# A change to a kernel

A Trainium2 kernel in raw Bass. Each change is traced through the code before it is run; then its result is given, and at the end why.

## The inputs

From the reference program:

~~~python
D_MODEL = 1024
BATCH = 1
SEQ = 512
DEPTH = 1
CHUNK = 64
QBLOCK = 128
PEER_BLOCK = 128
D_MIX = D_MODEL
SSD_WIDTH = D_MIX // 2
SSD_HEAD_DIM = 64
SSD_HEADS = SSD_WIDTH // SSD_HEAD_DIM
SSD_GROUPS = 2
SSD_HPG = SSD_HEADS // SSD_GROUPS
SSD_STATE = 128
SSD_CONV = 4
SSD_CONV_CH = SSD_WIDTH + 2 * SSD_GROUPS * SSD_STATE
DIFF_WIDTH = D_MIX - SSD_WIDTH
DIFF_HEAD_DIM = 64
DIFF_HEADS = DIFF_WIDTH // (2 * DIFF_HEAD_DIM)
ROPE_THETA = 10000.0
IN_WIDTH = SSD_WIDTH + SSD_CONV_CH + SSD_HEADS + 3 * DIFF_WIDTH
PEER_HEADS = 8
PEER_NKEYS = 128
PEER_EXPERTS = PEER_NKEYS * PEER_NKEYS
PEER_TOPK = 16
PEER_QDIM = 256
PEER_HALF = PEER_QDIM // 2
PLE_DIM = 256
EPS = 1e-6
kernel_name = "hybrid_ssd_diffattn_peer_block"
~~~

The reference program's inputs, by name, type and shape:

~~~text
x: float32 [1, 512, 1024]
p: float32 [1, 1, 512, 256]
positions: int32 [1, 512]
norm_mix_g: float32 [1, 1024]
w_in: float32 [1, 1024, 3080]
conv_w: float32 [1, 4, 1024]
conv_b: float32 [1, 1024]
dt_bias: float32 [1, 8]
a_log: float32 [1, 8]
d_skip: float32 [1, 8]
ssd_norm_g: float32 [1, 512]
q_norm_g: float32 [1, 64]
k_norm_g: float32 [1, 64]
lam_vecs: float32 [1, 4, 64]
diff_norm_g: float32 [1, 128]
w_out: float32 [1, 1024, 1024]
norm_ffn_g: float32 [1, 1024]
peer_wq: float32 [1, 1024, 2048]
peer_k1: float32 [1, 128, 128]
peer_k2: float32 [1, 128, 128]
peer_u: float32 [1, 16384, 1024]
peer_v: float32 [1, 16384, 1024]
ple_proj: float32 [1, 256, 1024]
ple_norm_g: float32 [1, 1024]
ple_gate_norm_g: float32 [1, 1024]
ple_gate_w: float32 [1, 1024, 1024]
~~~

## The kernel

This version passes the check below. Parts that the changes do not touch are left out, as marked.

~~~python
import collections
import functools
import math
from contextlib import ExitStack
import numpy as np
import concourse.bass as bass
from concourse import mybir
F32 = mybir.dt.float32
F32R = mybir.dt.float32r
I32 = mybir.dt.int32
BF16 = mybir.dt.bfloat16
U32 = mybir.dt.uint32
# ... lines 13 to 15 left out
P = 128
T = 512
D = 1024
TB = T // P
DC = D // P
HD = 64
SSD_H, SSD_G, SSD_N, SSD_W = 8, 2, 128, 512
HPG = SSD_H // SSD_G
TAPS = 4
DIFF_H = 4
CHUNK = 64
XBC_C = 1024 // P
PH, NK, TOPK = 8, 128, 16
LISTS = 2 * PH
# ... lines 30 to 49 left out
K_END = 736
# ... lines 51 to 53 left out
C_END = 64
UR = 4
# ... lines 56 to 58 left out
KB = 1024
# ... lines 60 to 64 left out
DT = T - P
# ... lines 66 to 68 left out
XT = 16
XG = P // XT
XK = PAIRS // XG
DS = DT - XT
# ... lines 73 to 79 left out
        self.eng, self.sem, self.count, self.last = eng, sem, {}, None
# ... lines 81 to 84 left out
        self.last = (sem, n)
# ... lines 86 to 100 left out
class Weights:
    WIDTH = 256
    PIECE = 2
    def __init__(self, sb, new_sem, tag, count, raw=None, hi=None, lo=None, first_in_pieces=False):
        self.count, self.pieces = count, DC // self.PIECE if first_in_pieces else 1
        ring = lambda name, dtype: [t[:, i, :, :] for t in [sb(f"{tag}_w_{name}", [P, 2, DC, self.WIDTH], dtype)] for i in range(2)]
        self.raw = raw or ring("raw", F32)
        self.hi = hi or ring("hi", F32R)
        self.lo = lo or ring("lo", F32R)
        self.loaded, self.hi_ready, self.lo_ready = (
            [new_sem(f"{tag}_w_{n}{i}") for i in range(2)] for n in ("loaded", "hi_ready", "lo_ready"))
# ... lines 112 to 123 left out
    def cut_first(self, pool):
        for k in range(self.pieces):
            cs = slice(k * self.PIECE, (k + 1) * self.PIECE)
            pool.wait_ge(self.piece_loaded[k], 16)
            pool.tensor_scalar(self.hi[0][:, cs, :], self.raw[0][:, cs, :], 1.0, 1.0, ALU.mult, ALU.mult).then_inc(self.hi_ready[0], 1)
            pool.wait_ge(self.hi_ready[0], k + 1)
            pool.tensor_tensor(self.lo[0][:, cs, :], self.raw[0][:, cs, :], self.hi[0][:, cs, :].bitcast(F32), ALU.subtract)\
                .then_inc(self.lo_ready[0], 1)
    def load(self, sp, n, src):
        if n >= 2:
            sp.wait_ge(self.lo_ready[n % 2], self.cuts(n - 2))
        sp.dma_start(self.raw[n % 2], src.rearrange("p (c n) -> p c n", c=DC)).then_inc(self.loaded[n % 2], 16)
    def cut_one(self, pool, n):
# ... lines 137 to 140 left out
        pool.tensor_scalar(self.hi[s], self.raw[s], 1.0, 1.0, ALU.mult, ALU.mult).then_inc(self.hi_ready[s], 1)
        pool.wait_ge(self.hi_ready[s], self.cuts(n))
        pool.tensor_tensor(self.lo[s], self.raw[s], self.hi[s].bitcast(F32), ALU.subtract).then_inc(self.lo_ready[s], 1)
# ... lines 144 to 148 left out
    def ready(self, pe, n):
        pe.wait_ge(self.lo_ready[n % 2], self.cuts(n))
        return self.hi[n % 2], self.lo[n % 2]
# ... lines 152 to 162 left out
        last = pe.matmul(out, left(1, d), right(0, d), start=False, stop=closes and final, skip_group_check=shared_bank)
    return last
def turn_blocks(pe, bank, name, made, per_block, src, ident):
    outs = {}
    def turn(t, c):
        if c not in outs:
            outs[c] = bank.take(pe, name, c)
# ... lines 170 to 182 left out
def mixer_tiles():
    out = []
    def add(name, ready, value, ring):
        out.append((name, ready, value, ring))
# ... lines 187 to 230 left out
            add(("csb", t, g), "decay_ready", 2 * t + g + 1, AHEAD_BANKS)
    scan_ahead(0)
    add(("cb", 0), "m_ready", 2, CB_BANK)
    scan_ahead(1)
    for t in range(TB):
        if t + 1 < TB:
            add(("cb", t + 1), "m_ready", 2 * t + 4, CB_BANK)
        add(("y", t), "y_added", t + 1, Y_BANK)
        if t:
            add(("yo", t), "y_ready", t, YO_BANK)
        if t < TB - 1:
            add(("st", t), "state_ready", t + 1, STATE_BANK)
        if t == 0:
            for k in range(Z_EARLY, TB):
                add(("z", TB + k), "z_copied", TB + k - Z_EARLY + 1, AHEAD_BANKS)
        if t + 2 < TB:
            scan_ahead(t + 2)
    for c in range(DC // 2):
        add(("yTs", c), "nT_ready", DC + DC // 2 + c + 1, (4, 5, 6, 7))
    for t in range(TB):
        add(("h", t), "h_ready", t + 1, (t,))
    for t in range(TB):
        add(("h", TB + t), "h_ready", TB + t + 1, FROM_FOUR)
    for c in range(DC):
        add(("hnT", c), "hn_ready", c + 1, FROM_FOUR)
    for f in range(LISTS):
# ... lines 257 to 263 stand in the diff
        self.index, self.place, self.before = {}, {}, {}
        turn, last = collections.Counter(), {}
        for n, (name, ready, value, ring) in enumerate(tiles):
            b = ring[turn[ring] % len(ring)]
            turn[ring] += 1
            self.index[name], self.place[name], self.before[name] = n, b, last.get(b)
            last[b] = (ready, value)
    def end(self, *name):
        return self.done, self.index[name] + 1 - self.skip
    def at(self, *name):
        return self.psum[:, self.place[name], :]
    def take(self, pe, *name):
        if self.before[name]:
            s, v = self.before[name]
            pe.wait_ge(self.sems[s], v)
        return self.at(*name)
    def filled(self, eng, *name):
        eng.wait_ge(self.done, self.index[name] + 1 - self.skip)
        return self.at(*name)
def mixer_and_retrieval(nc, shared, io, h_dram, e_dram, hx_dram):
    h = shared["h"]
    con, cols = shared["con"], shared["cols"]
    hn_hi, hn_lo, scores, hn_at = (shared[k] for k in ("hn_hi", "hn_lo", "scores", "hn_at"))
    hn = (hn_hi, hn_lo)
    N_XBC = 6
    N_PLE = N_XBC + XBC_C // 2
    N_Z = N_PLE + 1
    N_OUT = N_Z + 2
    N_Q = N_OUT + 4
    new_sem = Semaphores(nc)
    with ExitStack() as ctx:
        sb = lambda n, s, d=F32: ctx.enter_context(nc.sbuf_tensor(n, s, d))
        names = ["high_ready", "nT_ready", "x_again", "wdt_hi_ready", "wdt_lo_ready", "conv_done", "dtT_ready", "dtraw_done", "v_ready", "z_copied", "z_ready", "qkT_ready", "xs_ready",
                 "btok_ready", "ncs_ready", "decay_ready", "m_ready", "y_ready", "state_ready", "probs_ready",
                 "attnT_ready", "o_ready", "h_ready", "const_loaded", "dtw_loaded", "pe_tile", "act_line",
                 "dve_line", "sumsq_ready", "root_ready", "xn_ready", "sine_asked", "sine_ready",
                 "qksq_ready", "qksum_ready", "qkroot_ready", "qk_ready", "xbc_ready", "abs_ready", "edt_ready",
                 "dt_asked", "lam_asked", "lam_exp", "xdt_ready", "ecs_ready", "attn_ready", "bias_ready",
                 "fin_sq", "fin_root", "mix_ready", "aexp_ready", "alog_go",
                 "hsq_ready", "hsum_ready", "hroot_ready", "hxn_ready", "hhigh_ready", "hn_ready", "qT_ready", "scores_ready",
                 "k_loaded", "gain_loaded", "h_stored", "row_ready", "late_stored", "con_loaded", "cols_loaded", "p_loaded", "pThi_ready", "pT_ready", "e_ready", "e_stored",
                 "scan_ready", "eps_set", "ssd_sums", "ssd_root", "o_squared", "e_sums", "e_root", "mask_set", "attn_summed", "gated", "y_added"]
        sem = {n: new_sem("m_" + n) for n in names}
        x_loaded = [new_sem(f"m_x_loaded{t}") for t in range(TB)]
        psum = ctx.enter_context(nc.psum_tensor("m_psum", [P, 8, 512], F32))
        bank = Banks(psum, mixer_tiles(), sem, sem["pe_tile"])
        ring_at = nc.sbuf_base
        weights = Weights(sb, new_sem, "m", N_Q + LISTS // 2, first_in_pieces=True)
# ... lines 312 to 318 stand in the diff
                              + [(sem["attn_summed"], TB), bank.end("h", TB - 1)]
                              + [(sem["attn_summed"], 2 * TB), bank.end("h", 2 * TB - 1)]
                              + [bank.end("pq", 2 * n + 1) for n in range(LISTS // 2)])
        wdt_at = nc.sbuf_base
        wdt = sb("m_wdt", [P, DC, SSD_H])
        ident16 = nc.alloc_sbuf_tensor_at("m_ident16", [P, P], BF16, offset=wdt_at)
        neg16 = nc.alloc_sbuf_tensor_at("m_neg16", [P, P], BF16, offset=nc.sbuf_base)
        wdt_hi = sb("m_wdt_hi", [P, DC, SSD_H], F32R)
        wdt_lo = sb("m_wdt_lo", [P, DC, SSD_H], F32R)
        rows = sb("m_rows", [P, R_END])
        qx_at = nc.sbuf_base
        nT_hi = sb("m_nT_hi", [P, DC, T], F32R)
        nT_lo = sb("m_nT_lo", [P, DC, T], F32R)
        nT = (nT_hi, nT_lo)
        qx = nc.alloc_sbuf_tensor_at("r_qx", [P, LISTS, T], F32, offset=qx_at)
        mix = h
        at = lambda n, s, kb, d=F32: nc.alloc_sbuf_tensor_at(n, s, d, offset=hn_at + kb * KB)
        zs = at("m_zs", [P, TB, SSD_W], 0)
        v = at("m_v", [P, TB, 512], 8)
        xs = at("m_xs", [P, TB, SSD_W], 16)
        btok = at("m_btok", [P, TB, SSD_G * SSD_N], 24)
        tab = at("m_tab", [P, 4, TB, 2, HD // 2], 28)
        xbcT = at("m_xbcT", [P, XBC_C, T], 32)
        qkT = at("m_qkT", [P, 2 * DIFF_H, T], 48)
        e = at("e_raw", [P, TB, D], 16)
        pin = at("e_p", [P, TB, PLE], 0)
        yd = [at(f"m_yd_{part}", [P, DC // 2, T], 48 + 8 * i, F32R) for i, part in enumerate(("hi", "lo"))]
# ... lines 346 to 354 left out
        pT_hi = nc.alloc_sbuf_tensor_at("e_pT_hi", [P, PC, T], F32R, offset=pT_at)
# ... lines 356 to 361 left out
        pT_lo = nc.alloc_sbuf_tensor_at("e_pT_lo", [P, PC, T], F32R, offset=dec_at)
# ... lines 363 to 387 left out
        qT = lambda hh: qkT[:, hh, :]
        kT = lambda hh: qkT[:, DIFF_H + hh, :]
        units = [(b, hh) for b in range(TB) for hh in range(DIFF_H)]
        block = ctx.enter_context(nc.Block())
        @block.sync
        def _(sp):
# ... lines 394 to 430 left out
            for n in range(2, LISTS // 2):
                weights.load(sp, N_Q + n, io["w_q"][n])
            for n in range(N_Q + LISTS // 2 - 2, N_Q + LISTS // 2):
                sp.wait_ge(weights.lo_ready[n % 2], weights.cuts(n))
                for s in (2 * (n % 2), 2 * (n % 2) + 1):
                    sp.dma_start(u_raw[:, s, :], io["u_t"][s]).then_inc(tile_loaded[s], 16)
            sp.wait_ge(sem["h_stored"], 16 * TB)
            sp.wait_ge(sem["row_ready"], 2)
            sp.dma_start(hx_dram, xn(TB - 1)[P - XT:P, :]).then_inc(sem["late_stored"], 16)
            sp.wait_ge(sem["late_stored"], 16)
        @block.gpsimd
        def _(pool):
# ... lines 443 to 448 left out
            for n in range(2, N_Q + LISTS // 2):
# ... lines 450 to 452 left out
            for s in range(U_FIRST):
                pool.wait_ge(hi_ready[s], 1)
                pool.tensor_tensor(u_lo[:, s, :], u_raw[:, s, :], u_hi[:, s, :].bitcast(F32), ALU.subtract).then_inc(lo_ready[s], 1)
        @block.tensor
        def _(pe):
# ... lines 458 to 461 left out
            def project(n, name, half, t, made=None, cut_in=None, part=None):
                w = (weights.hi[0], weights.lo[0]) if cut_in else weights.ready(pe, n)
                out = (bank.at if part else functools.partial(bank.take, pe))(name, half * TB + t)[:, 0:256]
# ... lines 465 to 469 left out
            for n in range(N_XBC):
                if n == 4:
                    pe.wait_ge(sem["wdt_lo_ready"], 1)
                    out = bank.take(pe, "dtT", 0)
                    wd = (wdt_hi, wdt_lo)
                    tile_done(product(pe, out[0:SSD_H, :], lambda part, d: wd[part][:, d, :], lambda part, d: nT[part][:, d, :]))
                for t in range(TB):
                    project(n, "qkv"[n // 2], n % 2, t, made=(sem["nT_ready"], 0) if n == t == 0 else None,
                            cut_in=weights.lo_ready[0] if n == t == 0 else None)
                    if n == 4 and t == 1:
                        pe.wait_ge(sem["dtT_ready"], 1)
                        out = bank.take(pe, "dt", 0)
# ... lines 482 to 485 left out
            for i in range(2 * DIFF_H):
                out = bank.take(pe, "qkT", i)
                which, hh = i // DIFF_H, i % DIFF_H
                for b in range(TB):
                    last = pe.transpose(out[:, b * P:(b + 1) * P], qn[:, b, which, hh * P:(hh + 1) * P], ident)
                tile_done(last)
            pe.wait_ge(sem["p_loaded"], 16)
            for c in range(PC):
                out = bank.take(pe, "pT", c)
# ... lines 495 to 497 left out
            def score_unit(i):
                b, hh = units[i]
                kend = (b + 1) * P
                pair = [bank.take(pe, "s", i, c) for c in range(2)]
                for c in range(2):
                    rowsl = slice(c * HD, (c + 1) * HD)
                    tile_done(pe.matmul(pair[c][:, 0:kend], qT(hh)[rowsl, b * P:kend], kT(hh)[rowsl, 0:kend], start=True, stop=True))
            def layer_input(j):
# ... lines 506 to 508 left out
                out = bank.take(pe, "e", j)
# ... lines 510 to 515 left out
            def scan_input(c, part):
                w = weights.ready(pe, N_XBC + c // 2)
                out = bank.at("xbc", c) if part else bank.take(pe, "xbc", c)
# ... lines 519 to 533 left out
            for i in range(len(units) + 2):
# ... lines 535 to 538 left out
                if 0 <= i - 1 < len(units):
                    b, hh = units[i - 1]
                    pe.wait_ge(sem["attn_ready"], i)
                    out = bank.take(pe, "aT", i - 1)
# ... lines 543 to 545 left out
                if 0 <= i - 2:
                    b, hh = units[i - 2]
                    pe.wait_ge(sem["attnT_ready"], i - 1)
                    out = bank.take(pe, "o", i - 2)
                    for kb in range(b + 1):
                        last = pe.matmul(out[:, 0:P], attnT[:, i % 2, kb, :], v[:, kb, hh * P:(hh + 1) * P], start=(kb == 0), stop=(kb == b))
# ... lines 552 to 555 left out
            def turn_outputs(name, c0, made, per_block):
                outs = [bank.take(pe, name, c) for c in range(DC // 2)]
# ... lines 558 to 563 left out
            def attn_sums(half, t):
                w = wide(weights.ready(pe, N_OUT + 2 * half))
                out = bank.take(pe, "h", half * TB + t)
# ... lines 567 to 579 left out
            def scan_ahead(t):
                tok = slice(t * P, (t + 1) * P)
                out = bank.take(pe, "xsT", t)
# ... lines 583 to 585 left out
                out = bank.take(pe, "bc", t)
# ... lines 587 to 589 left out
                for g in range(SSD_G):
                    out = bank.take(pe, "csb", t, g)
# ... lines 592 to 597 left out
            def state_products(t):
                tok = slice(t * P, (t + 1) * P)
                out = bank.take(pe, "cb", t)
# ... lines 601 to 603 left out
            def scan_block(t):
# ... lines 605 to 607 left out
                out = bank.take(pe, "y", t)
                for hh in range(SSD_H):
                    last = pe.matmul(out[:, hh * HD:(hh + 1) * HD], Mt[t % 2][:, hh, :], xdt[t % 2][:, hh * HD:(hh + 1) * HD], start=True, stop=True)
                tile_done(last)
                if t:
                    pe.wait_ge(sem["state_ready"], t)
                    out = bank.take(pe, "yo", t)
# ... lines 615 to 617 left out
                if t < TB - 1:
                    pe.wait_ge(sem["btok_ready"], t + 1)
                    pe.wait_ge(sem["xdt_ready"], 2 * t + 2)
                    out = bank.take(pe, "st", t)
# ... lines 622 to 634 left out
                        project(N_Z + 1, "z", 1, k)
                if t + 2 < TB:
                    scan_ahead(t + 2)
                if t == TB - 2:
                    attn_sums(0, 1)
            attn_sums(0, 2)
            turn_outputs("yTs", 0, sem["scan_ready"], SSD_G)
            attn_sums(0, 3)
            for t in range(TB):
                scan_sums(0, t)
            for t in range(TB):
                attn_sums(1, t)
            for t in range(TB):
                scan_sums(1, t)
            turn_blocks(pe, bank, "hnT", sem["hxn_ready"], 1, lambda t, c: xn(t)[:, c * P:(c + 1) * P], ident)
            for f in range(LISTS):
                w = weights.ready(pe, N_Q + f // 2)
                out = bank.take(pe, "pq", f)
                tile_done(product(pe, out, lambda part, d: w[part][:, d, (f % 2) * P:(f % 2 + 1) * P], lambda part, d: hn[part][:, d, :],
                                  made=(sem["hn_ready"], 0) if f == 0 else None))
            pe.wait_ge(sem["k_loaded"], 16)
            pe.wait_ge(sem["qT_ready"], LISTS)
            for i in range(TB * LISTS // 4):
                t, f0 = i // 4, (i % 4) * 4
                out = bank.take(pe, "ps", i)
# ... lines 660 to 665 stand in the diff
            act.wait_ge(sem["eps_set"], 2)
            me.did(act.activation(small[:, 58:59], eps, ACT.Sqrt))
            for t in range(TB):
                act.wait_ge(x_loaded[t], 16)
                me.did(act.activation(mix[:, t, :], x_in[:, t, :], ACT.Square, accum_out=col(ss, t)), sem["sumsq_ready"])
                me.settle()
                me.did(act.activation(col(root, t), col(ss, t), ACT.Sqrt, scale=1.0 / D, bias=eps), sem["root_ready"])
            act.wait_ge(sem["cols_loaded"], 16)
            for c in range(DC):
                src = bank.filled(act, "xT", c)
                me.did(act.activation(nT_hi[:, c, :], src, ACT.Copy, scale=col(cols, C_MIX + c)), sem["high_ready"])
            act.wait_ge(sem["sine_asked"], 1)
            me.did(act.activation(ang[:, 3, :, :], ang[:, 0, :, :], ACT.Sin, scale=0.5), sem["sine_ready"])
            me.did(act.activation(ang[:, 4, :, :], ang[:, 0, :, :], ACT.Sin), sem["sine_ready"])
            for i in range(4 * TB):
                src = bank.filled(act, "qk"[i // (2 * TB)], i % (2 * TB))[:, 0:256]
                if i:
                    act.wait_ge(sem["qksum_ready"], i)
                me.did(act.activation(sqj[:, 0:256], src, ACT.Square), sem["qksq_ready"])
                act.wait_ge(sem["qksum_ready"], i + 1)
                me.did(act.activation(qks[:, 1, i, :], qks[:, 2, i, :], ACT.Sqrt, scale=1.0 / HD, bias=eps), sem["qkroot_ready"])
            me.did(act.copy(dtT, bank.filled(act, "dtT", 0)[0:SSD_H, :]), sem["dtT_ready"])
            act.wait_ge(sem["const_loaded"], 32)
            me.did(act.activation(a_rate, rows[:, R_ALOG:R_ALOG + 8], ACT.Exp), sem["aexp_ready"])
            act.wait_ge(sem["lam_asked"], 1)
# ... lines 691 to 712 left out
            for i in range(len(units) + 2):
                if i < len(units):
                    b, hh = units[i]
# ... lines 716 to 728 left out
                if 0 <= i - 1 < len(units):
                    b, hh = units[i - 1]
# ... lines 731 to 735 left out
                if 0 <= i - 2:
                    b, hh = units[i - 2]
                    src = bank.filled(act, "o", i - 2)
                    me.did(act.activation(qn[:, b, 0, hh * P:(hh + 1) * P], src[:, 0:P], ACT.Copy, scale=red[:, (i - 2) % 8, 6:7]), sem["o_ready"])
# ... lines 740 to 758 left out
            def decays(t):
# ... lines 760 to 768 left out
                for g in range(SSD_G):
# ... lines 770 to 773 left out
                    for r in range(HPG):
                        hh = g * HPG + r
                        me.did(act.activation(decs[t % 2][:, g, r, :], src[:, r * P:(r + 1) * P], ACT.Exp, bias=dts[:, X_NCS, t, hh:hh + 1]))
# ... lines 777 to 813 left out
            for c in range(DC):
                src = bank.filled(act, "hnT", c)
                me.did(act.activation(hn_hi[:, c, :], src, ACT.Copy, scale=col(cols, C_FFN + c)), sem["hhigh_ready"])
            weights.unused(act, N_Q - 1)
            for f in range(LISTS):
                src = bank.filled(act, "pq", f)
                me.did(act.copy(qx[:, f, :], src), sem["qT_ready"])
            for s in range(U_FIRST):
                act.wait_ge(tile_loaded[s], 16)
                act.copy(u_hi[:, s, :], u_raw[:, s, :]).then_inc(hi_ready[s], 1)
        @block.vector
        def _(dve):
# ... lines 826 to 887 left out
            DT = lambda i: dts[:, i, :, :]
# ... lines 889 to 914 left out
            def convolve(c):
# ... lines 916 to 918 left out
                for k in (2, 1, 0):
                    s = 3 - k
                    step(dve.scalar_tensor_tensor(xbcT[:, c, s:T], src[:, 0:T - s], tap(k), xbcT[:, c, s:T], ALU.mult, ALU.add),
                         sem["conv_done"] if k == 0 else None)
            def find_maxima(i):
                b, hh = units[i]
# ... lines 925 to 931 left out
            def combine(i):
                b, hh = units[i]
# ... lines 934 to 951 left out
            for t in range(TB):
                for hh in range(DIFF_H):
                    me.did(dve.scalar_tensor_tensor(mix[:, t, SSD_W + hh * P:SSD_W + (hh + 1) * P], qn[:, t, 0, hh * P:(hh + 1) * P],
                                                    col(rstdq, 8 + DIFF_H * t + hh), rows[:, R_DG:R_DG + P], ALU.mult, ALU.mult),
                           sem["mix_ready"] if hh == DIFF_H - 1 else None)
# ... lines 957 to 1017 left out
            me.did(dve.reciprocal(shared["e_rstd"][:, 0:TB], rootq[:, 24:28]))
# ... lines 1019 to 1029 left out
                        me.did(dve.tensor_scalar(xn(t), h[:, t, :], hst[:, 3, t:t + 1], None, ALU.mult), sem["hxn_ready"])
            dve.wait_ge(sem["e_stored"], 16 * TB)
            for c in range(DC):
                dve.wait_ge(sem["hhigh_ready"], c + 1)
                me.did(dve.scalar_tensor_tensor(hn_lo[:, c, :], bank.at("hnT", c), col(cols, C_FFN + c), hn_hi[:, c, :].bitcast(F32),
                                                ALU.mult, ALU.subtract), sem["hn_ready"])
            dve.wait_ge(sem["gain_loaded"], 16)
            dve.wait_ge(sem["h_stored"], 16 * TB)
            me.did(dve.tensor_tensor(h[:, TB - 1, :], xn(0), gain, ALU.mult), sem["row_ready"])
            dve.wait_ge(sem["pe_tile"], bank.index[("hnT", DC - 1)] + 1)
            me.did(dve.tensor_tensor(xn(TB - 1), xn(TB - 1), gain, ALU.mult), sem["row_ready"])
            for i in range(TB * LISTS // 4):
                src = bank.filled(dve, "ps", i)
                me.did(dve.tensor_copy(scores[:, i // 4, (i % 4) * 4:(i % 4) * 4 + 4, :], src.rearrange("p (l k) -> p l k", k=NK)),
                       sem["scores_ready"])
    new_sem.free()
def experts_and_embedding(nc, new_sem, shared, io, act_dram, gate_dram, h_dram, e_dram, hx_dram, xi_dram, xa_dram, out):
    con, hn_hi, hn_lo, scores, h = (shared[k] for k in ("con", "hn_hi", "hn_lo", "scores", "h"))
    hn_row = h[:, TB - 1, :]
    OPS = 5 * LISTS + 3 + 2 * len(BLOCKS) + 5 * PH + 2 + 6 + 4
    n_steps = NK
    turns = n_steps // UR
    n_body = DT // (8 * STEP_TOK)
    LOOP_C = LOOP_A + 8 * n_body
    OUTS = 2 * (TB - 1)
    with ExitStack() as ctx:
# ... lines 1056 to 1063 stand in the diff
        rows_known, dots_ready, w0_gelu = S("rows_known"), S("dots_ready"), S("w0_gelu")
        dve_line, hn_copied = S("dve_line"), S("hn_copied")
        ones_set, hx_loaded, x_known, x_stored, x_loaded = (S(n) for n in ("ones_set", "hx_loaded", "x_known", "x_stored", "x_loaded"))
        x_gelu, xa_stored, xa_back, x_weighted = (S(n) for n in ("x_gelu", "xa_stored", "xa_back", "x_weighted"))
        exp_ready, found_ready, all_turned, ids_ready = (S(n) for n in ("exp_ready", "found_ready", "all_turned", "ids_ready"))
        in_loaded, wg_ready, whi_ready, wlo_ready = (ring(n, 2) for n in ("in_loaded", "wg_ready", "whi_ready", "wlo_ready"))
        vrow_loaded, vrow_added = ring("vrow_loaded", UR), ring("vrow_added", UR)
        h0_loaded, h_loaded, h_added = S("h0_loaded"), S("h_loaded"), S("h_added")
        psum = ctx.enter_context(nc.psum_tensor("s_psum", [P, 8, 512], F32))
        psU = psum[:, 0:2, 0:DT]
        psG = psum[:, 2:4, :].rearrange("p a (n k) -> p a n k", k=P)
        hn_dot = psum[:, 4:6, :].rearrange("p a n -> p (a n)")
        turned = [psum[:, bank, 0:DT] for bank in (2, 6, 3)]
        iota_ps = psum[:, 6, DT:512]
        outs = [psum[:, o, :] for o in (2, 3, 6, 7, 0, 1)]
        raw_at = nc.sbuf_base
        lo_at = raw_at + 2 * UR * D * 4
        sb("s_tiles", [P, 3 * UR * D])
        raw, hi, lo = (shared[k] for k in ("raw", "hi", "lo"))
        assert raw_at == shared["ring_at"]
        more_at = nc.sbuf_base
        more_row = sb("s_more_row", [P, 1, D])
        acts = sb("s_acts", [P, UR, DT])
        w_at = nc.sbuf_base
        w_hi = sb("s_whi", [P, 2, UR, DT], F32R)
        w_lo = sb("s_wlo", [P, 2, UR, DT], F32R)
        late_rows = nc.alloc_sbuf_tensor_at("s_late_rows", [P, U_RING - TB, D], F32, offset=w_at + UR * DT * 4)
        hn_x = nc.alloc_sbuf_tensor_at("s_hn_x", [P, D], F32, offset=w_at)
        x_ids = nc.alloc_sbuf_tensor_at("s_x_ids", [P, PAIRS], U32, offset=w_at + D * 4)
        rows = [h[:, s, :] for s in range(TB - 1)] + [more_row[:, 0, :]] + [late_rows[:, s, :] for s in range(U_RING - TB)]
        gtile_at = nc.sbuf_base
        gtile = sb("s_gtile", [P, 2, NK, GT])
        work = gtile[:, :, :, :].rearrange("p a i t -> p a (i t)")
        match = [work[:, 0, 0:PH * FIRST * n].rearrange("p (h k c) -> p h k c", h=PH, k=FIRST) for n in (CAND_FIRST, CAND)]
        after_match = work[:, 0, PH * FIRST * CAND:]
        top = after_match[:, 0:PAIRS].rearrange("p (h k) -> p h k", h=PH)
        idi = after_match[:, 2 * PAIRS:4 * PAIRS].rearrange("p (j n) -> p j n", j=2).bitcast(I32)
        expert = psum[:, 2, 3 * PAIRS:4 * PAIRS].bitcast(I32)
        cut = {}
        at = 0
        for name, n in (("s_cur", LISTS * NK), ("best", LISTS * TOPK), ("bestf", LISTS * TOPK)):
            cut[name] = work[:, 1, at:at + n]
            at += n
        for name, bank, at_col, n in (("left", 2, 0, PAIRS), ("leftf", 2, PAIRS, PAIRS), ("cand0", 3, 0, PH * CAND),
                                      ("cand1", 6, 0, PH * CAND), ("cid", 7, 0, PH * CAND), ("posf", 2, 2 * PAIRS, PAIRS)):
            cut[name] = psum[:, bank, at_col:at_col + n]
        assert at <= NK * GT and PH * FIRST * CAND + 4 * PAIRS <= NK * GT
        assert PAIRS * 4 <= 512 and PH * CAND <= 512 and P <= 512 - DT
        s_cur = cut["s_cur"].rearrange("p (l k) -> p l k", l=LISTS)
        best, bestf = (cut[n].rearrange("p (l k) -> p l k", l=LISTS) for n in ("best", "bestf"))
# ... lines 1114 to 1116 left out
        vrows = nc.alloc_sbuf_tensor_at("s_vrows", [P, UR, D], F32, offset=shared["hn_at"])
# ... lines 1118 to 1131 left out
        x_acts = sb("s_x_acts", [P, XT])
# ... lines 1133 to 1136 left out
        besti = sb("s_besti", [P, LISTS, TOPK], U32)
# ... lines 1138 to 1140 left out
        hn_at, scores_at = shared["hn_at"], shared["hn_at"] + 32 * KB
        at = lambda name, shape, offset, dtype=F32: nc.alloc_sbuf_tensor_at(name, shape, dtype, offset=offset)
        W = [P, DC, Weights.WIDTH]
        e = at("e_e", [P, TB, D], hn_at)
        g_weights = Weights(
            sb, new_sem, "e", 4,
            raw=[at(f"e_w_raw{i}", W, hn_at + (16 + 8 * i) * KB)[:, :, :] for i in range(2)],
            hi=[at("e_w_hi0", W, gtile_at + 16 * KB, F32R)[:, :, :], at("e_w_hi1", W, scores_at, F32R)[:, :, :]],
            lo=[at("e_w_lo0", W, gtile_at + 24 * KB, F32R)[:, :, :], at("e_w_lo1", W, scores_at + 8 * KB, F32R)[:, :, :]])
        gain = at("e_gain", [P, D], more_at)
        junk = at("e_junk", [P, D], scores_at + 16 * KB)
        nT_hi = at("e_nT_hi", [P, DC, T], raw_at, F32R)
        nT_lo = at("e_nT_lo", [P, DC, T], lo_at, F32R)
# ... lines 1154 to 1157 left out
        cols, e_rstd = shared["cols"], shared["e_rstd"]
# ... lines 1159 to 1166 left out
        bank = Banks(psum, tiles, sem, sem["pe_tile"], skip=8)
# ... lines 1168 to 1170 left out
        block = ctx.enter_context(nc.Block())
        @block.sync
        def _(sp):
            def store_acts(step, s, turn):
                sp.wait_ge(act_ready[s], turn)
                sp.dma_start(act_dram[step], acts[:, s, :]).then_inc(act_stored[s], 16)
            def load_value(g, s):
                sp.wait_ge(lo_ready[s], g + turns)
                sp.dma_start(raw[:, s, :], io["v_t"][g * UR + s]).then_inc(tile_loaded[s], 16)
# ... lines 1180 to 1186 left out
            def load_scores(it, s):
                sp.wait_ge(lo_ready[s], it)
                sp.dma_start(raw[:, s, :], io["u_t"][it * UR + s]).then_inc(tile_loaded[s], 16)
                store_acts(it * UR + (s - UR), s, it)
            for g in range(XG):
                sp.dma_start(hn_x[g * XT:(g + 1) * XT, :], hx_dram).then_inc(hx_loaded, 16)
            sp.wait_ge(ones_set, 1)
            with sp.Fori(1, turns - 1) as it:
                for s in range(UR):
                    load_scores(it, s)
# ... lines 1197 to 1200 left out
            for s in range(UR):
                sp.wait_ge(act_stored[s], 16)
# ... lines 1203 to 1205 left out
            for s in range(UR):
                load_value(0, s)
                if s == 1:
                    for k in range(UR):
                        sp.wait_ge(act_stored[k], 16 * 2)
                    load_weights(1, 1, 0)
                store_acts(n_steps - UR + s, s, turns)
            for s in range(UR):
                sp.wait_ge(act_stored[s], 16 * turns)
# ... lines 1215 to 1245 left out
        def _(pool):
            pair_no = 0
            def low_part(n):
                s, it = n % UR, n // UR
                pool.wait_ge(hi_ready[s], it + 1)
                reached(pool, tile_used[s], it)
                pool.tensor_tensor(lo[:, s, :], raw[:, s, :], hi[:, s, :].bitcast(F32), ALU.subtract).then_inc(lo_ready[s], 1)
# ... lines 1253 to 1271 left out
                if n >= U_FIRST:
                    low_part(n)
                while pair_no < due(n):
                    gather()
            assert pair_no == PAIRS + XK
            def gather_values(n):
                k, g = n % UR, n // UR
                reached(pool, vrow_added[k], g)
                pool.indirect_dma_start(vrows[:, k, :], None, v_rows, bass.IndirectOffsetOnAxis(ap=v_row[:, n:n + 1], axis=0),
                                        bounds_check=NK * NK - 1).then_inc(vrow_loaded[k], 16)
            for n in range(UR - 1):
                low_part(n_steps + n)
            pool.wait_ge(tile_used[UR - 1], turns)
            for n in range(UR):
                gather_values(n)
            for n in range(UR, n_steps):
                if n % UR < UR - 1:
                    low_part(n_steps + n)
                gather_values(n)
            for par in range(2):
                pool.wait_ge(wg_ready[par], turns)
            g_weights.cut_one(pool, 0)
            for par in range(2):
                pool.wait_ge(wlo_ready[par], turns // 2)
            for n in range(1, 4):
                g_weights.cut_one(pool, n)
# ... lines 1298 to 1315 stand in the diff
                    score(it, s)
            for n in range(TURN_AT, TURN_AT + 2):
                score(n // UR, n % UR)
            pe.wait_ge(found_ready, 1)
            for j in range(3):
                for t in range(1, TB):
                    last = pe.transpose(turned[j][:, (t - 1) * P:t * P], found[:, t, j, :], ident)
            last.then_inc(all_turned, 1)
            for n in range(TURN_AT + 2, LOOP_A):
                score(n // UR, n % UR)
            def spread_and_score(j):
                for k in range(8):
                    par = k % 2
                    pe.wait_ge(spread_ready[par], 4 * j + k // 2 + 1)
                    for half in range(2):
                        reached(pe, gates_copied[half], 8 * j + k)
                        for n in range(4):
                            last = pe.matmul(psG[:, half, n, :], onehot[:, par, 0, 4 * half + n, :], onehot[:, par, 1, 4 * half + n, :],
                                             start=True, stop=True)
                        last.then_inc(gates_summed[half], 1)
                    score(2 * j + (LOOP_A // UR + k // UR), k % UR)
            spread_and_score(0)
            with pe.Fori(1, n_body) as j:
                spread_and_score(j)
            with pe.Fori(LOOP_C // UR, turns) as it:
                for s in range(UR):
                    score(it, s)
            def sum_values(g, par, turn, first=False, final=False):
                def add(o, s, ww, vv, start=False, stop=False):
                    t, half = o // 2, o % 2
                    return pe.matmul(outs[o], ww[:, par, s, t * P:(t + 1) * P], vv[:, s, half * 512:(half + 1) * 512], start=start, stop=stop)
                if first:
                    pe.wait_ge(whi_ready[par], turn)
                    pe.wait_ge(hi_ready[0], g + (turns + 1))
                    for o in range(OUTS):
                        add(o, 0, w_hi, hi, start=True)
                    pe.wait_ge(lo_ready[0], g + (turns + 1))
                    for o in range(OUTS):
                        add(o, 0, w_hi, lo)
                    pe.wait_ge(wlo_ready[par], turn)
                    for o in range(OUTS):
                        last = add(o, 0, w_lo, hi)
                    last.then_inc(tile_used[0], 1)
                else:
                    pe.wait_ge(wlo_ready[par], turn)
                for s in range(first, UR):
                    pe.wait_ge(lo_ready[s], g + (turns + 1))
                    for o in range(OUTS):
                        add(o, s, w_hi, hi)
                        add(o, s, w_hi, lo)
                        last = add(o, s, w_lo, hi, stop=(final and s == UR - 1))
                        if final and s == UR - 1:
                            last.then_inc(sem["out_done"], 1)
                    if not (final and s == UR - 1):
                        last.then_inc(tile_used[s], 1)
            for half in range(2):
                pe.wait_ge(gates_copied[half], 8 * n_body)
            for s in range(UR - 2, UR):
                pe.wait_ge(act_ready[s], turns)
# ... lines 1375 to 1382 left out
            for n in range(4):
# ... lines 1384 to 1386 left out
                for t in range(TB):
                    sums = bank.at("g", half * TB + t) if later else bank.take(pe, "g", half * TB + t)
# ... lines 1389 to 1393 left out
        def _(act):
            def split(it, s):
                act.wait_ge(tile_loaded[s], 16 * it + 16)
                reached(act, tile_used[s], it)
                reached(act, lo_ready[s], it)
                act.copy(hi[:, s, :], raw[:, s, :]).then_inc(hi_ready[s], 1)
            def gelu(it, s):
                act.wait_ge(tile_used[s], it + 1)
                reached(act, act_stored[s], 16 * it)
                act.activation(acts[:, s, 0:DS], psU[:, s % 2, 0:DS], ACT.Gelu).then_inc(act_ready[s], 1)
# ... lines 1404 to 1406 left out
            with act.Fori(1, EXP_AT // UR) as it:
                for s in range(UR):
                    split(it + (s + 2) // UR, (s + 2) % UR)
                    gelu(it, s)
            for n in range(EXP_AT, LOOP_A):
                if n == EXP_AT + 3:
# ... lines 1413 to 1415 left out
                    act.dma_start(xi_dram.rearrange("(g t) k -> t g k", g=XG), x_ids[P - XT:P, :].rearrange("t (g k) -> t g k", g=XG)).then_inc(x_stored, 16)
# ... lines 1417 to 1446 left out
            def take_back(g):
                act.dma_start(x_acts[g * XK:(g + 1) * XK, :], xa_dram[g * XT:(g + 1) * XT, :].rearrange("t k -> k t"), allow_slow_non_contiguous=True).then_inc(xa_back, 16)
# ... lines 1449 to 1452 left out
            with act.Fori(LOOP_C // UR, turns - 1) as it:
                for s in range(UR):
                    split(it + (s + 2) // UR, (s + 2) % UR)
                    gelu(it, s)
            def high_weights(par, turn, used):
                reached(act, tile_used[UR - 1], used)
# ... lines 1459 to 1499 left out
        def _(dve):
# ... lines 1501 to 1504 left out
            dve.memset(acts[:, :, DS:DT], 1.0).then_inc(ones_set, 1)
# ... lines 1506 to 1514 left out
            def retrieve(t, first_dot, n_dots):
# ... lines 1516 to 1522 left out
                for l in range(LISTS):
                    did(dve.max(best[:, l, 0:8], scores[:, t, l, :]))
                wait()
                for l in range(LISTS):
                    did(dve.max_index(besti[:, l, 0:8], best[:, l, 0:8], scores[:, t, l, :]))
                wait()
                for l in range(LISTS):
                    did(dve.match_replace(s_cur[:, l, :], best[:, l, 0:8], scores[:, t, l, :], LOWEST))
                wait()
                for l in range(LISTS):
                    did(dve.max(best[:, l, 8:16], s_cur[:, l, :]))
                wait()
                for l in range(LISTS):
# ... lines 1536 to 1552 left out
                for hh in range(PH):
                    did(dve.max(top[:, hh, 0:8], cand[0][:, hh, :]))
                wait()
                for hh in range(PH):
                    did(dve.max_index(pos[:, hh, 0:8], top[:, hh, 0:8], cand[0][:, hh, :]))
                for hh in range(PH):
                    did(dve.match_replace(cand[1][:, hh, :], top[:, hh, 0:8], cand[0][:, hh, :], LOWEST))
                wait()
                for hh in range(PH):
                    did(dve.max(top[:, hh, 8:16], cand[1][:, hh, :]))
                wait()
                for hh in range(PH):
                    did(dve.max_index(pos[:, hh, 8:16], top[:, hh, 8:16], cand[1][:, hh, :]))
# ... lines 1566 to 1621 left out
            for step_no in range(8 * n_body):
                if step_no == DS // STEP_TOK:
                    dve.wait_ge(xa_back, 16 * XG)
                    dve.tensor_tensor(pair[:, 1, DS:DT], pair[:, 1, DS:DT], x_acts[:, :], ALU.mult).then_inc(x_weighted, 1)
# ... lines 1626 to 1671 left out
            def low_values(g):
                dve.wait_ge(hi_ready[UR - 1], g + (turns + 1))
                dve.wait_ge(tile_used[UR - 1], g + turns)
                dve.tensor_tensor(lo[:, UR - 1, :], raw[:, UR - 1, :], hi[:, UR - 1, :].bitcast(F32), ALU.subtract).then_inc(lo_ready[UR - 1], 1)
# ... lines 1676 to 1718 left out
            dve.wait_ge(sem["root_ready"], 1)
            step(dve.reciprocal(st[:, 3, :, 0:1], st[:, 2, :, 0:1]), sem["rstd_ready"])
            dve.wait_ge(sem["e_loaded"], 16)
            dve.wait_ge(sem["gain_loaded"], 16)
            for i, (half, t, c0, c1) in enumerate(parts):
                cs = slice(half * 512 + c0, half * 512 + c1)
                g = gate[:, half * TB + t, c0:c1]
                step(dve.scalar_tensor_tensor(e[:, t, cs], e[:, t, cs], col(e_rstd, t), gain[:, cs], ALU.mult, ALU.mult))
                dve.wait_ge(sem["gate_ready"], i + 1)
                step(dve.tensor_tensor(g, g, e[:, t, cs], ALU.mult))
                me.did(dve.tensor_tensor(h[:, t, cs], h[:, t, cs], g, ALU.add), sem["added"])
    new_sem.free()
def block_kernel(nc, io, out):
    act_dram = nc.dram_tensor("act_scratch", [NK, P, DT], F32, kind="Internal").ap()
    gate_dram = nc.dram_tensor("gate_scratch", [DT // GT - KEPT, P, NK, GT], F32, kind="Internal").ap()
    h_dram = nc.dram_tensor("h_scratch", [TB, P, D], F32, kind="Internal").ap()
    e_dram = nc.dram_tensor("e_scratch", [TB, P, D], F32, kind="Internal").ap()
    hx_dram = nc.dram_tensor("late_rows_scratch", [XT, D], F32, kind="Internal").ap()
    xi_dram = nc.dram_tensor("late_ids_scratch", [P, XK], U32, kind="Internal").ap()
    xa_dram = nc.dram_tensor("late_acts_scratch", [P, XK], F32, kind="Internal").ap()
    with ExitStack() as ctx:
        sb = lambda c, n, s, d=F32: c.enter_context(nc.sbuf_tensor(n, s, d))
        shared = {"h": sb(ctx, "h", [P, TB, D]), "con": sb(ctx, "con", [P, K_END]), "cols": sb(ctx, "cols", [P, C_END]),
                  "e_rstd": sb(ctx, "e_rstd", [P, 2 * TB])}
        shared["hn_at"] = nc.sbuf_base
        shared["hn_hi"] = sb(ctx, "hn_hi", [P, DC, T], F32R)
# ... lines 1745 to 1751 stand in the diff
def constants():
    con = np.zeros((P, K_END), np.float32)
    i = np.arange(P)
    con[:, K_ID:K_ID + P] = i[:, None] == i[None, :]
    con[:, K_TRI:K_TRI + P] = i[:, None] <= i[None, :]
    con[:, K_NEG:K_NEG + P] = np.where(i[:, None] > i[None, :], NEG, 0.0)
    con[:, K_IOTA:K_IOTA + P] = i[None, :]
    con[:, K_URO:K_URO + P] = i[None, :] < CHUNK
    con[:, K_NRO:K_NRO + CHUNK] = NEG
    con[:, K_INV:K_INV + HD // 2] = 1.0 / (10000.0 ** (np.arange(0, HD, 2) / HD)).astype(np.float32)
    return con
def by_feature(g):
    g = np.asarray(g)
    n = g.shape[0] // P
    return np.ascontiguousarray(g.reshape(n, P, -1).transpose(1, 0, 2).reshape(P, -1))
def half_tiles(w, order):
    rows = D // 2
    return np.ascontiguousarray(np.stack([by_feature(w[d * rows:(d + 1) * rows, c * 512:(c + 1) * 512]) for c in range(2) for d in order]))
def weight_tiles(w, width=Weights.WIDTH):
    return np.ascontiguousarray(np.stack([by_feature(w[:, a:a + width]) for a in range(0, w.shape[1], width)]))
def kernel(**inputs):
    from concourse import bacc
    from concourse.bass_utils import run_bass_kernel_spmd
    a = {k: np.asarray(v) for k, v in inputs.items()}
    one = {k: v[0] for k, v in a.items() if k not in ("x", "positions")}
# ... lines 1777 to 1781 left out
    arrays = {
        "x": a["x"][0], "positions": a["positions"].reshape(TB, P).T, "p": one["p"][0],
        "consts": constants(),
        "rows": np.ascontiguousarray(np.broadcast_to(line, (P, R_END))),
        "cols": np.concatenate([by_feature(one["norm_mix_g"][:, None]), by_feature(one["norm_ffn_g"][:, None]),
                                by_feature(one["ple_gate_norm_g"][:, None]), by_feature(one["conv_w"].T),
# ... lines 1788 to 1792 left out
        "keys": np.concatenate([one["peer_k1"].T, one["peer_k2"].T], axis=1),
# ... lines 1794 to 1804 left out
    out = nc.dram_tensor("out_h", (T, D), F32, kind="ExternalOutput").ap()
    block_kernel(nc, io, out)
    r = run_bass_kernel_spmd(nc, [arrays], core_ids=[0])
    return r.results[0]["out_h"].reshape(1, T, D)
~~~

## The check

Each version is built for the chip and then run in the instruction-level simulator with its race detector on. The run must end, and the outputs must be finite and agree with the reference within bounds. A version can fail by a data race, a semaphore race, a deadlock, NaN or inf, wrong values, a read of memory that it has not written, or a refusal by the build. The simulator fills memory that was never written with NaN and refuses most reads of bytes that still belong to an earlier tile.

## Change 1, to the kernel above

~~~diff
--- before.py
+++ after.py
@@ -257,7 +257,18 @@
         add(("pq", f), "qT_ready", f + 1, FROM_FOUR)
     for i in range(TB * LISTS // 4):
         add(("ps", i), "scores_ready", i + 1, FROM_FOUR)
+    add(("u", 0), "scores_ready", TB * LISTS // 4, (0,))
     return out
+def score_products(pe, out, hi, lo, hn, lo_ready):
+    hn_hi, hn_lo = hn
+    dense = lambda t, d: t[:, d, P:P + DS]
+    for d in range(DC):
+        pe.matmul(out, hi[:, d * P:(d + 1) * P], dense(hn_hi, d), start=(d == 0), stop=False)
+        pe.matmul(out, hi[:, d * P:(d + 1) * P], dense(hn_lo, d), start=False, stop=False)
+    pe.wait_ge(*lo_ready)
+    for d in range(DC):
+        last = pe.matmul(out, lo[:, d * P:(d + 1) * P], dense(hn_hi, d), start=False, stop=(d == DC - 1))
+    return last
 class Banks:
     def __init__(self, psum, tiles, sems, done, skip=0):
         self.psum, self.sems, self.done, self.skip = psum, sems, done, skip
@@ -312,7 +323,7 @@
         u_raw, u_hi, u_lo = (nc.alloc_sbuf_tensor_at(f"u_{n}", [P, UR, D], d, offset=ring_at + 16 * KB * i)
                              for i, (n, d) in enumerate((("raw", F32), ("hi", F32R), ("lo", F32R))))
         shared["raw"], shared["hi"], shared["lo"], shared["ring_at"] = u_raw, u_hi, u_lo, ring_at
-        tile_loaded, hi_ready, lo_ready = (shared[k] for k in ("tile_loaded", "hi_ready", "lo_ready"))
+        tile_loaded, hi_ready, lo_ready, tile_used = (shared[k] for k in ("tile_loaded", "hi_ready", "lo_ready", "tile_used"))
         weights.last_products([bank.end(name, half * TB + TB - 1) for name in "qkv" for half in range(2)]
                               + [bank.end("xbc", 2 * n + 1) for n in range(XBC_C // 2)] + [bank.end("e", 2 * TB - 1)]
                               + [bank.end("z", half * TB + TB - 1) for half in range(2)]
@@ -660,6 +671,8 @@
                 for j in range(4):
                     last = pe.matmul(out[:, j * NK:(j + 1) * NK], qx[:, f0 + j, t * P:(t + 1) * P], keys[:, j % 2, :], start=True, stop=True)
                 tile_done(last)
+            pe.wait_ge(hi_ready[0], 1)
+            score_products(pe, bank.take(pe, "u", 0)[:, 0:DS], u_hi[:, 0, :], u_lo[:, 0, :], hn, (lo_ready[0], 1)).then_inc(tile_used[0], 1)
         @block.scalar
         def _(act):
             me = Line(act, sem["act_line"])
@@ -1056,8 +1069,8 @@
         sb = lambda n, s, d=F32: ctx.enter_context(nc.sbuf_tensor(n, s, d))
         S = lambda n: new_sem("s_" + n)
         ring = lambda n, k: [S(f"{n}{i}") for i in range(k)]
-        tile_loaded, hi_ready, lo_ready = (shared[k] for k in ("tile_loaded", "hi_ready", "lo_ready"))
-        tile_used, act_ready, act_stored = (ring(n, UR) for n in ("tile_used", "act_ready", "act_stored"))
+        tile_loaded, hi_ready, lo_ready, tile_used = (shared[k] for k in ("tile_loaded", "hi_ready", "lo_ready", "tile_used"))
+        act_ready, act_stored = (ring(n, UR) for n in ("act_ready", "act_stored"))
         spread_ready, gates_summed, gates_copied = (ring(n, 2) for n in ("spread_ready", "gates_summed", "gates_copied"))
         gates_stored = ring("gates_stored", 2)
         row_loaded, dotted = ring("row_loaded", U_RING), ring("dotted", U_RING)
@@ -1298,18 +1311,10 @@
         @block.tensor
         def _(pe):
             def score(it, s):
-                def add(uu, d, hh, start=False, stop=False):
-                    return pe.matmul(psU[:, s % 2, 0:DS], uu[:, s, d * P:(d + 1) * P], hh[:, d, P:T - XT], start=start, stop=stop)
                 pe.wait_ge(hi_ready[s], it + 1)
                 reached(pe, act_ready[(s + 2) % UR], it + (1 if s >= 2 else 0))
-                for d in range(DC):
-                    add(hi, d, hn_hi, start=(d == 0))
-                    add(hi, d, hn_lo)
-                pe.wait_ge(lo_ready[s], it + 1)
-                for d in range(DC):
-                    last = add(lo, d, hn_hi, stop=(d == DC - 1))
-                last.then_inc(tile_used[s], 1)
-            for s in range(UR):
+                score_products(pe, psU[:, s % 2, 0:DS], hi[:, s, :], lo[:, s, :], (hn_hi, hn_lo), (lo_ready[s], it + 1)).then_inc(tile_used[s], 1)
+            for s in range(1, UR):
                 score(0, s)
             with pe.Fori(1, TURN_AT // UR) as it:
                 for s in range(UR):
@@ -1745,7 +1750,7 @@
         shared["hn_lo"] = sb(ctx, "hn_lo", [P, DC, T], F32R)
         shared["scores"] = sb(ctx, "scores", [P, TB, LISTS, NK])
         of_experts = Semaphores(nc)
-        for name in ("tile_loaded", "hi_ready", "lo_ready"):
+        for name in ("tile_loaded", "hi_ready", "lo_ready", "tile_used"):
             shared[name] = [of_experts(f"s_{name}{i}") for i in range(UR)]
         mixer_and_retrieval(nc, shared, io, h_dram, e_dram, hx_dram)
         experts_and_embedding(nc, of_experts, shared, io, act_dram, gate_dram, h_dram, e_dram, hx_dram, xi_dram, xa_dram, out)
~~~

### Trace

1. The diff, hunk by hunk.
- Hunk 1: adds tile `("u", 0)` with ring `(0,)` and consumer value `("scores_ready", 16)`. Adds `score_products`, which reads `hn_*[:, d, P:P + DS]`.
- Hunk 2: the mixer takes `tile_used` from `shared`.
- Hunk 3: the mixer's PE stream ends with score (0, 0) into bank 0 of `m_psum`, columns 0:DS. It waits on `hi_ready[0]` and `lo_ready[0]`, reads `u_hi`, `u_lo`, `hn`, and increments `tile_used[0]`.
- Hunk 4: the experts phase takes `tile_used` from `shared` instead of making its own ring.
- Hunk 5: `score` calls `score_products`; the first loop starts at s = 1.
- Hunk 6: `tile_used` is allocated by `of_experts` before the mixer.

2. Slices and operands. DT = 512 − 128 = 384, XT = 16, DS = 368. The old slice `P:T - XT` is 128:496 and the new `P:P + DS` is 128:496. `hi[:, s, :][:, d*P:(d+1)*P]` names the same elements as `uu[:, s, d*P:(d+1)*P]`. The order of 16 matmuls, the wait and 8 more is unchanged, with `start` on the first and `stop` on the last. The output is 368 fp32 columns, inside one bank. Both operands are F32R in SBUF and the output is PSUM.

3. Tile list. Does the new entry shift any index? It is appended last, so every `index` stays. Ring `(0,)` already occurs through `add(("h", t), "h_ready", t + 1, (t,))` at t = 0. The place is `ring[turn % 1]` = bank 0. The new matmul does not call `tile_done`, so `pe_tile` counts stay as they were, and nothing calls `filled` on "u". The value `("scores_ready", 16)` is only stored into `last[0]` after the final lookup, so it is never waited on.

4. Bank 0 in the mixer. Can the new write collide with a reader of the earlier tile? `take` waits on `before[("u", 0)]`, the consumer value of the last tile placed in bank 0. Among the printed tiles whose ring is printed too, that is `("h", 0)` with `("h_ready", 1)`. The values of `FROM_FOUR`, `AHEAD_BANKS` and the other bank constants are left out. Whichever tile came last on bank 0, `last.get(b)` records it, so `take` waits for its reader. If the "ps" tiles cycle through other banks, the DVE's `tensor_copy` of them touches banks the new matmuls do not. If one uses bank 0, `take` waits on its `scores_ready` value. Both cases are ordered.

5. Accumulation bits. The first new matmul has `start=True`. The Trainium skill, "PSUM — Partial Sum Buffer", states that such a matmul clears the bits over its whole bank on the written quadrants, and that this breaks another open group there. The `h` group of bank 0 closed before `h_ready` reached 1, and the "ps" matmuls are single with `start=True, stop=True`. No group is open in bank 0.

6. Operands `u_hi[:, 0, :]` and `u_lo[:, 0, :]`. Who writes them before the read? ACT runs `act.copy(u_hi[:, s, :], u_raw[:, s, :]).then_inc(hi_ready[s], 1)` and Pool runs the subtract into `u_lo[:, s, :]` with `.then_inc(lo_ready[s], 1)`, both for s in `range(U_FIRST)`. The value of `U_FIRST` is left out; the experts' `if n >= U_FIRST: low_part(n)` and `split(it + (s + 2) // UR, (s + 2) % UR)` show it as the count of slots done ahead. With any value of at least 1, slot 0 is written in the mixer. PE waits `hi_ready[0] >= 1` before the first matmul and `lo_ready[0] >= 1` before the last eight. Each semaphore gets one increment in the mixer, so each wait has a single meaning.

7. Aliasing. `u_hi` and `u_lo` lie at `ring_at + 16 KB` and `+ 32 KB`, over the weights' hi and lo rings. The writes to them are unchanged; the new access is a read ordered after those writes. The next writer of slot 0 is `split(1, 0)`, which waits `reached(act, tile_used[0], 1)`, and `low_part(4)`, which waits `reached(pool, tile_used[0], 1)`. That value now comes from the completion of the last new matmul, so overwrite follows read.

8. Operand `hn`. `hn_lo` is written by the DVE with `hn_ready`, each chunk after `hhigh_ready`. The first "pq" product passes `made=(sem["hn_ready"], 0)` and reads all eight chunks of `hn[part][:, d, :]`; the waits inside `product` are left out. The new matmuls follow on the same PE stream, behind those waits. In the printed mixer tail nothing writes `hn_hi` or `hn_lo` again: the DVE writes `h`, `xn` and `scores`.

9. Deadlock. ACT's `u_hi` copy needs `tile_loaded[0]`, which SP's DMA raises after `weights.lo_ready` of the last two weight tiles. ACT reaches the copy after the 16 "pq" copies. All those depend on PE work issued before the new lines. Pool's subtract needs only `hi_ready[0]` and the end of its weight loop. Nothing in the mixer waits on `tile_used[0]`. The waits form no cycle.

10. Counts of `tile_used[0]`. Before: score(0, 0) gave 1, score(1, 0) gave 2, up to `turns` = 128 / 4 = 32. After: the mixer gives 1, score(1, 0) gives 2, the last gives 32. `gelu(it, 0)` waits `it + 1`: 1, then 17 at it = 16, then 32. The semaphore belongs to `of_experts`, so the mixer's `new_sem.free()` acts on another `Semaphores` object. Four more semaphores are live during the mixer; the total cannot be formed from the printed lines, against 256 in hardware.

11. Waits removed with score(0, 0). These are `hi_ready[0] >= 1`, `lo_ready[0] >= 1` and `reached(act_ready[2], 0)`. The first two moved along; the third has value 0. score(0, 1) has its own waits. score(0, 2) rewrites `psU[:, 0]` after `act_ready[0] >= 1`, that is after gelu(0, 0) has read it.

12. The moved result. Who writes `psU[:, 0, 0:DS]` under the name `s_psum` before gelu(0, 0) reads it? Nobody now does: the bytes were written under `m_psum`, whose context has closed. Both tensors are `[P, 8, 512]` fp32, 16 KiB per partition, which is all of PSUM, so bank 0 of one is bank 0 of the other. The Trainium skill, "PSUM — Partial Sum Buffer", states that PSUM data is not reset, so the values on the chip are right. The other printed experts' views at the start use banks 2 to 7, so bank 0 is intact. But the check refuses most reads of bytes that still belong to an earlier tile. The SBUF aliases are handled differently: the experts reuse the same handles `shared["raw"]`, `shared["hi"]`, `shared["lo"]` for data carried over. No such sharing exists for PSUM; `s_psum` is a fresh `nc.psum_tensor`. The lines that issue the gelus of it = 0 (1404 to 1406) are left out, yet `Fori(1, ...)` starts at 1 and score(0, 2) waits on `act_ready[0] >= 1`, so gelu(0, 0) must run before any write of that bank under the new name.

13. Weighing. Ordering, counts, slices and deadlock all close on printed lines. The one open fault is step 12: ACT's `activation(acts[:, 0, 0:DS], psU[:, 0, 0:DS], ACT.Gelu)` reads `s_psum` bytes last written through `m_psum`, on every schedule. The forecast is a refused read of another tile's data at the first gelu of the experts phase; a pass would need the simulator to let ownership carry across the two PSUM tensors.

Verdict before the run: it reads memory that it has not written, or goes out of bounds (chance of passing: 25 in 100).

### Result

The version read memory that it had not written, or went out of bounds.

~~~text
RuntimeError: Attempt to read data for psum tensor s_psum (id: 2) accessed memory that's potentially conflicting with
  - m_psum (line 319, 
~~~

## Trying a fix

Step 12 found this fault. The message has `s_psum` read while `m_psum` owns its bytes; its cut second entry names line 319. Only score (0, 0) crosses the phases. A repair must give both phases one PSUM handle, as `shared["hi"]` does in SBUF.

~~~diff
--- before.py
+++ after.py
@@ -317,5 +317,5 @@
         sem = {n: new_sem("m_" + n) for n in names}
         x_loaded = [new_sem(f"m_x_loaded{t}") for t in range(TB)]
-        psum = ctx.enter_context(nc.psum_tensor("m_psum", [P, 8, 512], F32))
+        psum = shared["psum"]
         bank = Banks(psum, mixer_tiles(), sem, sem["pe_tile"])
         ring_at = nc.sbuf_base
@@ -1083,5 +1083,5 @@
         vrow_loaded, vrow_added = ring("vrow_loaded", UR), ring("vrow_added", UR)
         h0_loaded, h_loaded, h_added = S("h0_loaded"), S("h_loaded"), S("h_added")
-        psum = ctx.enter_context(nc.psum_tensor("s_psum", [P, 8, 512], F32))
+        psum = shared["psum"]
         psU = psum[:, 0:2, 0:DT]
         psG = psum[:, 2:4, :].rearrange("p a (n k) -> p a n k", k=P)
@@ -1750,4 +1750,5 @@
         shared["hn_lo"] = sb(ctx, "hn_lo", [P, DC, T], F32R)
         shared["scores"] = sb(ctx, "scores", [P, TB, LISTS, NK])
+        shared["psum"] = ctx.enter_context(nc.psum_tensor("b_psum", [P, 8, 512], F32))
         of_experts = Semaphores(nc)
         for name in ("tile_loaded", "hi_ready", "lo_ready", "tile_used"):
~~~

The mixer's matmul and the first gelu now name the same tensor, whose context stays open through both phases. Its 16 KiB per partition replace two tensors of that size which were never open together, so PSUM still fits and every bank keeps its place. The remaining risk is a left-out line that writes bank 0 before gelu(0, 0). It looks small. Chance of passing: 86 in 100.

The patched version passed the check.

The run confirms that one PSUM tensor held open over both phases ends the refusal; the patched version was not run on a chip. It changes only which tensor the source names. It adds no wait and moves no bank, so the engines do the same work as before. The patch therefore quiets the check and removes no fault that a chip would meet. Two sentences written before the run need correction. The message shows one entry, `m_psum`, and line 319 stands in that entry; no second entry is printed. One handle was also not the only possible repair, since copying the score out of PSUM within the mixer would remove the crossing read too. The moved score stays in the mixer and nothing of the change is given up. The printed code shows no other PSUM result carried between the phases.

## Why change 1 failed

The deciding rule comes from the check: most reads through one tensor of bytes last written through another are refused. In the passing kernel both allocations stood too, but score(0, 0) wrote `psU` in the experts phase, through the tensor that the gelu then read.

Only the checker objects (not run on a chip). Each tensor takes 8 × 512 × 4 = 16384 bytes per partition, all of PSUM, so the banks coincide. `tile_used[0]` orders the read.

The trace in hindsight. Step 12 decided it, and it holds. Several steps rested on left-out lines. Step 4 lacked the bank constants and step 5 the closing of the `h` group. Step 6 lacked `U_FIRST`, step 8 the waits in `product`, step 10 the semaphore total, and step 12 the first gelu's issue.

Step 13 is therefore too strong where it says that ordering, counts, slices and deadlock all close on printed lines. The message settles step 13's doubt: ownership does not carry across two PSUM tensors. The patched version keeps every wait and count of the change and passes, which bears out the orderings and counts of steps 4 to 11 in the simulator only.

To carry over. When a write is moved into an earlier phase while its on-chip result is read in a later one, check that both phases address the bytes through the same tensor handle. For most reads, equal addresses under two allocations do not satisfy the simulator when the later phase reads before it writes.
